# A change to a kernel

A Trainium2 kernel in Tile. Each change is traced through the code before it is run; then its result is given, and at the end why.

## The inputs

From the reference program:

~~~python
D_MODEL = 1024
BATCH = 1
SEQ = 256
DEPTH = 2
CHUNK = 64
Q_BLOCK = 128
D_FF = 2816
NORM_EPS = 1e-6
A_HEADS = 4
A_QK_DIM = 64
A_V_DIM = 2 * A_QK_DIM
A_WIDTH = A_HEADS * A_V_DIM
A_COLS = 3 * A_WIDTH
B_HEAD_DIM = 64
B_WIDTH = D_MODEL - A_WIDTH
B_HEADS = B_WIDTH // B_HEAD_DIM
B_DECAY_RANK = 64
B_A_RANK = 64
B_GATE_RANK = 128
B_VRES_RANK = 32
B_LN_EPS = 64e-5
B_COLS = 3 * B_WIDTH + B_DECAY_RANK + B_A_RANK + B_GATE_RANK
B_SPLITS = [B_WIDTH, 2 * B_WIDTH, 3 * B_WIDTH, 3 * B_WIDTH + B_DECAY_RANK,
            3 * B_WIDTH + B_DECAY_RANK + B_A_RANK]
EVEN_IN = A_COLS + B_COLS
C_HEADS = 4
C_QK_DIM = D_MODEL // C_HEADS
C_V_DIM = 2 * C_QK_DIM
C_QK_WIDTH = C_HEADS * C_QK_DIM
C_V_WIDTH = C_HEADS * C_V_DIM
ODD_IN = 2 * C_QK_WIDTH + 2 * C_V_WIDTH
N_EVEN = (DEPTH + 1) // 2
N_ODD = DEPTH // 2
kernel_name = 'hybrid_diffattn_rwkv7_retention_macaron'
~~~

The reference program's inputs, by name, type and shape:

~~~text
x: float32 [1, 256, 1024]
norms: float32 [2, 6, 1024]
ffn_wgu: float32 [2, 2, 1024, 5632]
ffn_wd: float32 [2, 2, 2816, 1024]
even_w_in: float32 [1, 1024, 3328]
even_w_out: float32 [1, 1024, 1024]
diff_lam: float32 [1, 4, 64]
diff_subln: float32 [1, 128]
rwkv_mu: float32 [1, 1792]
rwkv_vec: float32 [1, 7, 512]
rwkv_w_up: float32 [1, 64, 512]
rwkv_a_up: float32 [1, 64, 512]
rwkv_g_up: float32 [1, 128, 512]
rwkv_v0: float32 [0, 512]
rwkv_v_down: float32 [0, 512, 32]
rwkv_v_up: float32 [0, 32, 512]
odd_w_in: float32 [1, 1024, 6144]
odd_w_out: float32 [1, 2048, 1024]
~~~

## The kernel

This version passes the check below. Parts that the changes do not touch are left out, as marked.

~~~python
import math
from contextlib import ExitStack
import numpy as np
import concourse.bass as bass
import concourse.tile as tile
from concourse import mybir
F32 = mybir.dt.float32
F32R = mybir.dt.float32r
BF16 = mybir.dt.bfloat16
AF = mybir.ActivationFunctionType
ALU = mybir.AluOpType
AX = mybir.AxisListType
PSUM = bass.MemoryType.PSUM
P = 128
D = 1024
# ... lines 16 to 18 left out
EPS = 1e-6
LN_EPS = 64e-5
# ... lines 21 to 24 left out
LAG = 3
U_FFN, U_EVEN, U_ODD = 3 * NCH, 17, 32
PLAN = [("ffn", 0, 0), ("even", 0, 0), ("ffn", 0, 1), ("ffn", 1, 0), ("odd", 1, 0), ("ffn", 1, 1)]
SIZES = {"ffn": U_FFN, "even": U_EVEN, "odd": U_ODD}
def _columns(spec):
    at, n = {}, 0
    for name, w in spec:
        at[name] = (n, n + w)
# ... lines 33 to 41 left out
PR, PR_N = _columns(
    [("gpre", 6 * 8), ("mu_k", 4), ("mu_r", 4), ("mu_s", 3), ("k_k", 4), ("k_a", 4), ("r_k", 8)]
)
def _constants():
# ... lines 46 to 69 left out
    put("dist", np.where(j // 64 <= i // 64, -np.abs(i - j).astype(f), f(-1e30)))
    put("ind", np.arange(2)[None, :] == p // 64)
    co = np.zeros((P, 4, 2, P), np.float64)
    for h in range(4):
        lg = math.log(1.0 - 2.0 ** (-5.0 - h))
        jj, ii = np.arange(P)[:, None], np.arange(P)[None, :]
        co[:, h, 0] = np.exp(lg * (128 + ii - jj))
        co[:, h, 1] = np.where(jj // 64 <= ii // 64, np.exp(lg * np.abs(ii - jj)), 0.0)
    co = (co / 16.0).astype(f).reshape(P, CO_N)
    return c0, ce, co
def _layout(inputs):
    a = {n: np.asarray(v) for n, v in inputs.items()}
    f = np.float32
    def cols(w, k_tiles=4):
        k, n = w.shape
        return w.reshape(-1, k_tiles, P, n).transpose(0, 2, 1, 3).reshape(-1, P, k_tiles * n)
    def ffn(l, j):
        gu = a["ffn_wgu"][l, j].reshape(2, 4, P, 2, NCH, 256).transpose(4, 0, 2, 1, 3, 5).reshape(NCH, 2, P, 2048)
        dn = cols(a["ffn_wd"][l, j], 2)
        out = []
        for c in range(NCH):
            out += [gu[c, 0], gu[c, 1]]
            if c:
                out.append(dn[c - 1])
        return out + [dn[NCH - 1]]
    def even():
# ... lines 96 to 105 stand in the diff
        def ch(c):
            return list(cols(w[:, c : c + 512]))
        for c in range(2):
            out += ch(c * 512) + ch(1024 + c * 512)
        for h in range(4):
            out += ch(2048 + h * 512) + ch(4096 + h * 512)
            if h:
                out += wo[2 * h - 2 : 2 * h]
        return out + wo[6:8]
    units = []
    for kind, l, j in PLAN:
        units += ffn(l, j) if kind == "ffn" else even() if kind == "even" else odd()
    wts = np.ascontiguousarray(np.stack(units))
    par = np.zeros((P, PR_N), f)
    def put(name, v):
        s, e = PR[name]
        par[: v.shape[0], s:e] = v
# ... lines 123 to 127 left out
    s, _ = PR["mu_s"]
# ... lines 129 to 134 left out
    s, _ = PR["r_k"]
# ... lines 136 to 141 left out
    ups = np.zeros((P, 3, 512), f)
    ups[:64, 0] = a["rwkv_w_up"][0]
    ups[64, 0] = w0
    ups[:64, 1] = a["rwkv_a_up"][0]
    ups[64, 1] = a0
    ups[:, 2] = a["rwkv_g_up"][0]
    c0, ce, co = _constants()
    return {
        "x": np.ascontiguousarray(a["x"].reshape(SEQ, D)),
        "wts": wts,
        "par": par,
        "rows": np.ascontiguousarray(rows),
        "ups": ups,
# ... lines 155 to 159 left out
class Trunk:
    def __init__(self, ctx, tc, io, out, plan):
        self.tc, self.nc, self.io, self.out, self.plan = tc, tc.nc, io, out, plan
        nc = self.nc
        pool = lambda *a, **k: ctx.enter_context(tc.tile_pool(*a, **k))
# ... lines 165 to 173 stand in the diff
        self.mhalf = self.sb.tile([P, 4], F32, name="mhalf")
        self.x = []
        for b in range(2):
            t = self.sb.tile([P, D], F32, name=f"x{b}")
            nc.scalar.dma_start(out=t, in_=io["x"][b * P : (b + 1) * P, :])
            self.x.append(t)
            if b == 0:
                nc.scalar.dma_start(out=self.ident, in_=io["c0"])
                nc.scalar.dma_start(out=self.par, in_=io["par"])
        nc.vector.memset(self.mhalf, -0.5)
        self.gp = {}
        self.n_units = sum(SIZES[s[0]] for s in plan)
        self.pos = [0, 0]
        self.raws, self.split, self.n_dma, self.n_split = {}, {}, 0, 0
    def col(self, name, i=0, rows=P):
        s = PR[name][0] + i
        return self.par[:rows, s : s + 1]
    def t2(self, name, n=512):
        t = self.sb.tile([P, 516], F32, tag="t2", name=name, bufs=5)
# ... lines 193 to 202 stand in the diff
        nc = self.nc
        lim = min(2 * self.n_units, 2 * min(self.pos) + NW)
        while self.n_split < lim:
            while self.n_dma < min(2 * self.n_units, self.n_split + NRAW):
                i = self.n_dma
                r = self.raw_p.tile([P, 1024], F32, tag="raw", name="raw")
# ... lines 209 to 212 left out
            r = self.raws.pop(i)
            h = self.w_p.tile([P, 1024], F32R, tag="wh", name="wh")
            l = self.w_p.tile([P, 1024], F32R, tag="wl", name="wl")
            nc.scalar.copy(out=h, in_=r)
            nc.vector.tensor_tensor(out=l, in0=r, in1=h.bitcast(F32), op=ALU.subtract)
            self.split.setdefault(i // 2, []).append((h, l))
            self.n_split += 1
    def proj(self, ps, u, first, last, xT, width=512):
        w = self.split[u]
        xh, xl = xT
        n = 2048 // width
        k0 = 0 if first else 8 - n
        mm = self.nc.tensor.matmul
        for i in range(n):
            h, l = w[2 * i // n]
            c = slice(i % (n // 2) * width, (i % (n // 2) + 1) * width)
            kt = k0 + i
            mm(ps[:, :width], lhsT=xh[:, kt, :], rhs=h[:, c], start=first and i == 0, stop=False)
            mm(ps[:, :width], lhsT=xh[:, kt, :], rhs=l[:, c], start=False, stop=False)
            mm(ps[:, :width], lhsT=xl[:, kt, :], rhs=h[:, c], start=False, stop=last and i == n - 1)
    def outp(self, acc, u, hT, first, last):
        w = self.split[u]
        hh, hl = hT
        mm = self.nc.tensor.matmul
        for n in range(2):
            for t in range(2):
# ... lines 239 to 241 left out
                mm(acc[n], lhsT=hh[:, tt], rhs=wh[:, c], start=first and t == 0, stop=False)
                mm(acc[n], lhsT=hh[:, tt], rhs=wl[:, c], start=False, stop=False)
                mm(acc[n], lhsT=hl[:, tt], rhs=wh[:, c], start=False, stop=last and t == 1)
    def turn(self, b, src):
        nc = self.nc
        tp = self.tp()
        for t in range(2):
            nc.tensor.transpose(tp[:, t * P : (t + 1) * P], src[:, t * P : (t + 1) * P], self.ident)
        hh = self.sb.tile([P, 256], F32R, tag=f"hh{b}", name="hh", bufs=2)
        hl = self.sb.tile([P, 256], F32R, tag=f"hl{b}", name="hl", bufs=2)
        nc.scalar.copy(out=hh, in_=tp[:, :256])
        nc.vector.tensor_tensor(out=hl, in0=tp[:, :256], in1=hh.bitcast(F32), op=ALU.subtract)
        return hh, hl
    def power(self, v, eps, n=1, name="rs"):
        s = self.small(n, "pw_in")
        r = self.small(n, name, bufs=6)
# ... lines 258 to 263 stand in the diff
        xl = self.sb.tile([P, 8, P], F32R, tag=f"xl{b}", name="xl")
        for q in range(2):
            tp = self.tp()
            for i in range(4):
                kt = q * 4 + i
                nc.tensor.transpose(tp[:, i * P : (i + 1) * P], x[:, kt * P : (kt + 1) * P], self.ident)
            for i in range(4):
                kt = q * 4 + i
                g = self.col("gpre", gi * 8 + kt)
                t = tp[:, i * P : (i + 1) * P]
                nc.scalar.mul(out=xh[:, kt, :], in_=t, mul=g)
# ... lines 275 to 284 stand in the diff
            self.row(t, R_GPOST + i * D, D)
            self.gp = {i: t}
        return self.gp[i]
    def post(self, b, acc, gi, half):
        nc, x = self.nc, self.x[b]
        s = 2.0 if half else 1.0
        gp = self.gpost(gi)
# ... lines 292 to 310 stand in the diff
                out=x[:, c], in0=yg[q], scalar=rs[:, 0:1], in1=x[:, c], op0=ALU.mult, op1=ALU.add
            )
    def ffn(self, b, u, l, j):
        nc = self.nc
        gi = l * 3 + 2 * j
        xT, rs = self.pre(b, gi)
        self.gpost(gi)
# ... lines 318 to 324 stand in the diff
            if c:
                hT[c - 1] = self.turn(b, hs.pop(c - 1))
            self.proj(ps, u, False, True, xT)
            u += 1
            t = self.t2("sgh")
            sg, h = t[:, :256], t[:, 256:]
            nc.scalar.activation(out=sg, in_=ps[:, :256], func=AF.Silu, scale=rs[:, 0:1])
            nc.vector.scalar_tensor_tensor(
                out=h, in0=ps[:, 256:], scalar=rs[:, 0:1], in1=sg, op0=ALU.mult, op1=ALU.mult
            )
            hs[c] = h
# ... lines 336 to 342 stand in the diff
        self.outp(acc, u, self.turn(b, hs.pop(NCH - 1)), False, True)
        self.post(b, acc, gi, True)
        yield
    def odd(self, b, u, l, j):
        nc, mx = self.nc, self.mix
        gi = l * 3 + 1
        xT, rs = self.pre(b, gi)
# ... lines 350 to 353 left out
            self.shared["dec"] = t
        dec = self.shared["dec"]
# ... lines 356 to 362 stand in the diff
            self.proj(ps, u, False, True, xT)
            u += 1
            yield ps
        def turned(ps, name, bufs=1):
            z = self.t2("z")
            nc.scalar.mul(out=z, in_=ps, mul=rs[:, 0:1])
            tp = self.tp()
            for i in range(4):
                nc.tensor.transpose(tp[:, i * P : (i + 1) * P], z[:, i * P : (i + 1) * P], self.ident)
            t = mx.tile([P, 4, P], F32, tag=name, name=name, bufs=bufs)
            nc.vector.tensor_copy(out=t.rearrange("p a b -> p (a b)"), in_=tp)
            return t
        for c in range(2):
            for ps in chunk():
                yield
            qT = turned(ps, f"qT{b}")
            for ps in chunk():
                yield
            kT = turned(ps, f"kT{b}", 2)
            self.shared[f"kT{b}{c}"] = kT
            keys = [self.shared[f"kT{kb}{c}"] for kb in range(b + 1)]
            sp = self.tp("sp")
            for h in range(2):
                for kb in range(b + 1):
                    o = (h * (b + 1) + kb) * P
                    for i in range(2):
                        nc.tensor.matmul(
                            sp[:, o : o + P], lhsT=keys[kb][:, 2 * h + i, :], rhs=qT[:, 2 * h + i, :],
# ... lines 391 to 393 left out
            nc.vector.tensor_tensor(
                out=sT[:, 2 * c : 2 * c + 2].rearrange("p h k i -> p (h k) i"),
                in0=sp[:, :n].rearrange("p (a i) -> p a i", i=P),
# ... lines 397 to 399 left out
        acc = None
        ms = {}
# ... lines 402 to 408 stand in the diff
                u += 1
                if h == 3 and i == 1:
                    self.post(b, acc, gi, False)
                yield
        for h in range(4):
            for ps in chunk():
                yield
            v = mx.tile([P, 512], F32, tag=f"v{b}", name="v", bufs=3 - b)
            nc.scalar.mul(out=v, in_=ps, mul=rs[:, 0:1])
            self.shared[f"v{b}{h}"] = v
            yp = self.tp("yp")
# ... lines 420 to 427 stand in the diff
            for ps in chunk():
                yield
            sg = self.t2("sg")
            nc.scalar.activation(out=sg, in_=ps, func=AF.Silu, scale=rs[:, 0:1])
            m = mx.tile([P, 512], F32, tag=f"m{b}", name="m", bufs=2)
            nc.vector.tensor_tensor(out=m, in0=sg, in1=y, op=ALU.mult)
            ms[h] = m
            if h:
                yield from out(h - 1)
        yield from out(3)
    def even(self, b, u, l, j):
        nc, mx, io = self.nc, self.mix, self.io
        gi = l * 3 + 1
        xT, rs = self.pre(b, gi)
        self.gpost(gi)
        S = self.shared
        if not S:
            self.even_setup()
        mm, V = nc.tensor.matmul, nc.vector
        ce = lambda name: S["ce"][:, CE[name][0] : CE[name][1]]
# ... lines 448 to 454 stand in the diff
            self.proj(ps, u, False, True, xT)
            u += 1
            yield ps
        def scaled(ps, t):
            nc.scalar.mul(out=t, in_=ps, mul=rs[:, 0:1])
            return t
        def transposes(z, n):
            tp = self.tp()
            for i in range(n):
                nc.tensor.transpose(tp[:, i * P : (i + 1) * P], z[:, i * P : (i + 1) * P], self.ident)
            return tp
        def shifted(parts, name):
            zm = T2("zm", 516).rearrange("p (a t) -> p a t", a=4)
            if b:
                first = S[f"last_{name}"]
            else:
                last = S[f"last_{name}"] = mx.tile([P, 4], F32, name=f"last_{name}")
            for src, mu, omu, dst, i in parts:
                r = src.shape[0]
                nc.scalar.mul(out=zm[:r, i, 1:], in_=src, mul=mu)
                if b:
                    V.tensor_copy(out=zm[:r, i, 0:1], in_=first[:r, i : i + 1])
                else:
                    V.memset(zm[:r, i, 0:1], 0.0)
                    V.tensor_copy(out=last[:r, i : i + 1], in_=zm[:r, i, P : P + 1])
# ... lines 480 to 486 stand in the diff
        scaled(ps[:, :256], z[:, :256])
        tp = self.tp()
        nc.tensor.transpose(tp[:64, 0:P], z[:, 0:64], self.ident)
        nc.tensor.transpose(tp[:64, P : 2 * P], z[:, 64:128], self.ident)
        nc.tensor.transpose(tp[:, 2 * P : 3 * P], z[:, 128:256], self.ident)
        low = T2("low")[:, : 3 * P].rearrange("p (a t) -> p a t", a=3)
        om = S["om"]
        shifted(
            [
                (tp[:64, 0:P], self.col("mu_s", 0, 64), om[:64, 8:9], low[:64, 0], 0),
                (tp[:64, P : 2 * P], self.col("mu_s", 1, 64), om[:64, 9:10], low[:64, 1], 1),
                (tp[:, 2 * P : 3 * P], self.col("mu_s", 2), om[:, 10:11], low[:, 2], 2),
            ],
            "s",
        )
        nc.scalar.activation(out=low[:64, 0], in_=low[:64, 0], func=AF.Tanh)
        V.memset(low[64:65, 0:2], 1.0)
        sxg = mx.tile([P, P], F32, tag=f"sxg{b}", name="sxg")
# ... lines 505 to 516 stand in the diff
        nc.scalar.activation(out=ta.rearrange("p a b -> p (a b)"), in_=pa, func=AF.Tanh, scale=0.5)
        yield
        def feature(name, mu, om_at):
            z = scaled(ps, T2("z"))
            tp = transposes(z, 4)
            d = mx.tile([P, 4, P], F32, tag=f"f{name}", name=f"f{name}")
            shifted(
                [
                    (tp[:, i * P : (i + 1) * P], self.col(mu, i), om[:, om_at + i : om_at + i + 1], d[:, i], i)
# ... lines 526 to 530 left out
        for ps in chunk():
            yield
        fk = feature("k", "mu_k", 0)
        for ps in chunk():
            yield
        fr = feature("r", "mu_r", 4)
        F = self.rwkv_features(b, fk, fr, th, ta)
        for i, ps in enumerate(chunk()):
            if i == 0:
                yield
# ... lines 541 to 586 stand in the diff
                self.post(b, acc, gi, False)
            yield
    def even_setup(self):
        nc, mx, S = self.nc, self.mix, self.shared
        V = nc.vector
        t = mx.tile([P, CE_N], F32, name="ce")
        nc.gpsimd.dma_start(out=t, in_=self.io["ce"])
        S["ce"] = t
        t = mx.tile([P, 3, 512], F32, name="ups")
        nc.gpsimd.dma_start(out=t, in_=self.io["ups"])
        S["ups"] = t
        S["muv"] = mx.tile([P, 512], F32, name="muv")
        self.row(S["muv"], R_MUV, 512)
        om = mx.tile([P, 20], F32, name="om")
        for name, at, n in (("mu_k", 0, 4), ("mu_r", 4, 4), ("mu_s", 8, 3)):
            s = PR[name][0]
            V.tensor_scalar(
                out=om[:, at : at + n], in0=self.par[:, s : s + n], scalar1=-1.0, scalar2=1.0, op0=ALU.mult, op1=ALU.add
            )
        s = PR["k_a"][0]
        V.tensor_scalar(out=om[:, 11:15], in0=self.par[:, s : s + 4], scalar1=0.5, scalar2=None, op0=ALU.mult)
        V.tensor_scalar(
            out=om[:, 15:19], in0=self.par[:, s : s + 4], scalar1=-0.5, scalar2=1.0, op0=ALU.mult, op1=ALU.add
        )
        S["om"] = om
        S["akT"] = mx.tile([P, 4, 2 * P], F32, name="akT")
        sub = mx.tile([P, P], F32, name="sub")
        self.row(sub, R_SUB, P)
        V.tensor_scalar(out=sub, in0=sub, scalar1=1.0 - LAM_INIT, scalar2=None, op0=ALU.mult)
        S["sub"] = sub
        lv = self.t2("lv")[:, :256]
        self.row(lv, R_LAM, 256)
        pr = self.t2("lp")[:, :128]
        l2 = self.small(2, "l2", 1)
# ... lines 621 to 624 left out
        V.tensor_reduce(out=l2, in_=pr.rearrange("p (a c) -> p a c", a=2), axis=AX.X, op=ALU.add)
        nc.scalar.activation(out=l2, in_=l2, func=AF.Exp)
        nl = mx.tile([P, 1], F32, name="nl")
        V.scalar_tensor_tensor(
# ... lines 629 to 646 stand in the diff
            for m in range(2):
                V.scalar_tensor_tensor(
                    out=s[:, m], in0=sp[m][:, :n], scalar=0.125 / slope, in1=dist, op0=ALU.mult, op1=ALU.add
                )
            mxv = self.small(2, "mx")
            V.tensor_reduce(out=mxv, in_=s, axis=AX.X, op=ALU.max)
            V.tensor_scalar(out=mxv, in0=mxv, scalar1=-slope, scalar2=None, op0=ALU.mult)
            sm = self.small(2, "sm")
            for m in range(2):
                nc.scalar.activation(
                    out=s[:, m], in_=s[:, m], func=AF.Exp, scale=slope, bias=mxv[:, m : m + 1],
                    accum_out=sm[:, m : m + 1],
                )
            ri = self.small(2, "ri")
            V.reciprocal(out=ri, in_=sm)
            V.tensor_tensor(out=ri[:, 1:2], in0=ri[:, 1:2], in1=S["nl"], op=ALU.mult)
            V.tensor_scalar(out=s[:, 1], in0=s[:, 1], scalar1=ri[:, 1:2], scalar2=None, op0=ALU.mult)
            V.scalar_tensor_tensor(
                out=s[:, 0], in0=s[:, 0], scalar=ri[:, 0:1], in1=s[:, 1], op0=ALU.mult, op1=ALU.add
            )
# ... lines 667 to 688 stand in the diff
        ce = lambda name: S["ce"][:, CE[name][0] : CE[name][1]]
        om = S["om"]
        ar = mx.tile([P, 4, 2, P], F32, tag=f"ar{b}", name="ar")
        be = mx.tile([P, 4, P], F32, tag=f"be{b}", name="be")
        ka = mx.tile([P, 4, P], F32, tag=f"ka{b}", name="ka")
        ends = mx.tile([P, 2, 4], F32, tag=f"ends{b}", name="ends")
        nd = mx.tile([P, 8], F32, tag=f"nd{b}", name="nd")
# ... lines 696 to 702 stand in the diff
            wx = mx.tile([P, 2, P + 1], F32, tag="wx", name="wx")
            wi = mx.tile([P, 2, P + 1], F32, tag="wi", name="wi")
            A.activation(out=wx, in_=pc, func=AF.Exp, scale=-KW)
            A.activation(out=wi, in_=pc, func=AF.Exp, scale=KW)
            kk = mx.tile([P, 2, P], F32, tag="kk", name="kk")
            for i in range(2):
                t = 2 * g + i
                V.tensor_scalar(out=kk[:, i], in0=fk[:, t], scalar1=self.col("k_k", t), scalar2=None, op0=ALU.mult)
            V.scalar_tensor_tensor(out=be[:, T], in0=ta[:, T], scalar=1.0, in1=kk, op0=ALU.add, op1=ALU.mult)
            V.tensor_tensor(out=be[:, T], in0=be[:, T], in1=wi[:, :, 1:], op=ALU.mult)
            V.tensor_tensor(out=ar[:, T, 0], in0=kk, in1=wx[:, :, :P], op=ALU.mult)
            for i in range(2):
                t = 2 * g + i
                V.tensor_scalar(
                    out=ta[:, t], in0=ta[:, t], scalar1=om[:, 11 + t : 12 + t], scalar2=om[:, 15 + t : 16 + t],
                    op0=ALU.mult, op1=ALU.add,
                )
            V.tensor_tensor(out=ta[:, T], in0=ta[:, T], in1=fk[:, T], op=ALU.mult)
            V.tensor_tensor(out=ka[:, T], in0=ta[:, T], in1=wi[:, :, 1:], op=ALU.mult)
            V.tensor_tensor(out=ar[:, T, 1], in0=fr[:, T], in1=wx[:, :, 1:], op=ALU.mult)
            nc.gpsimd.tensor_tensor(out=fr[:, T], in0=fr[:, T], in1=ta[:, T], op=ALU.mult)
# ... lines 724 to 730 stand in the diff
                mm(pn[:, 4 + 2 * i : 6 + 2 * i], lhsT=fr[:, 2 * g + i], rhs=self.par[:, s : s + 2], start=True, stop=True)
            n = nd[:, 4 * g : 4 * g + 4]
            V.tensor_scalar(out=n, in0=pn[:, 0:4], scalar1=1e-24, scalar2=-2.0, op0=ALU.max, op1=ALU.mult)
            V.reciprocal(out=n, in_=n)
            V.tensor_copy(out=bon[:, 4 * g : 4 * g + 4], in_=pn[:, 4:8])
        return ar, be, ka, ends, nd, bon
    def rwkv(self, b, g, F, v, sxg, mr):
# ... lines 738 to 746 stand in the diff
        halves = (lo, hi)
        vh = lambda h: v[:, (4 * g + h) * 64 : (4 * g + h + 1) * 64]
        ar, be, ka = (t[:, 2 * g : 2 * g + 2] for t in F[:3])
        ends = F[3]
        nd, bon = (t[:, 4 * g : 4 * g + 4] for t in F[4:])
        pl = pair("pl", 64)
# ... lines 753 to 757 left out
        for h in range(4):
            V.scalar_tensor_tensor(
                out=ln[:, h], in0=pl[h % 2][:, h // 2], scalar=nd[:, h : h + 1], in1=ce("sl"),
                op0=ALU.mult, op1=ALU.mult,
# ... lines 762 to 768 stand in the diff
        A.copy(out=nt, in_=pt)
        xx, yy, pp = h4("xx"), h4("yy"), h4("pp")
        V.tensor_tensor(out=xx, in0=ln, in1=m4("m1"), op=ALU.mult)
        V.tensor_tensor(out=xx, in0=xx, in1=m4("eye"), op=ALU.add)
        V.transpose(out=yy, in_=xx)
        yield
        def gram(lhs, rhs, mask, name):
            t = h4("gram", P, 3)
            p = pair(name, P)
# ... lines 778 to 780 left out
            for h in range(2):
                V.tensor_tensor(
                    out=t[:, h::2], in0=p[h], in1=mask[:, None, :].to_broadcast([P, 2, P]), op=ALU.mult
# ... lines 784 to 795 stand in the diff
            V.tensor_tensor(out=yy, in0=p2, in1=yy, op=ALU.add)
            if b2 < 32:
# ... lines 798 to 800 left out
            if b2 == 16:
                nf = mx.tile([64, 4, 64], F32, tag="nf", name="nf", bufs=2)
                po = pair("po", 64)
# ... lines 804 to 806 left out
                for h in range(2):
                    A.copy(out=nf[:, h::2], in_=po[h][lo])
            yield
        s0 = None
        if b:
            sc = self.small(2, "sc")
            V.tensor_tensor(
                out=sc, in0=S["ends0"][:, 1, 2 * g : 2 * g + 2], in1=ends[:, 0, 2 * g : 2 * g + 2], op=ALU.mult
            )
            s0 = mx.tile([P, 2, 64], F32, tag="s0", name="s0", bufs=2)
            V.tensor_tensor(out=s0, in0=S[f"st{g}"], in1=bc4(sc), op=ALU.mult)
        R, Z = h4("R"), h4("ln")
        pr = pair("pr", 64)
# ... lines 820 to 822 left out
            if b:
                mm(pr[h % 2][:, i], lhsT=ar[r, i, 0], rhs=s0[r, i], start=False, stop=True)
# ... lines 825 to 836 stand in the diff
            V.scalar_tensor_tensor(
# ... lines 838 to 844 stand in the diff
        yield
# ... lines 846 to 858 stand in the diff
                mm(pst[r, i], lhsT=bt[:, 2 + i, r], rhs=vh(h), start=False, stop=True)
            A.copy(out=st, in_=pst)
            S[f"st{g}"] = st
            S["ends0"] = ends
        gk = gram(ka, ar[:, :, 1], ce("mk")[:, P:], "pk")
        gb = gram(be, ar[:, :, 1], ce("mk")[:, P:], "pg")
        py = pair("py", 64)
# ... lines 866 to 871 left out
        yield
        mean = self.small(4, "mean")
        for h in range(2):
            V.tensor_reduce(out=mean[:, h::2], in_=py[h], axis=AX.X, op=ALU.add)
        V.tensor_scalar(out=mean, in0=mean, scalar1=1.0 / 64, scalar2=None, op0=ALU.mult)
# ... lines 877 to 880 left out
        A.activation(out=sq, in_=yc, func=AF.Square, scale=0.125)
        var = self.small(4, "var")
        V.tensor_reduce(out=var, in_=sq, axis=AX.X, op=ALU.add)
        r4 = self.power(var, LN_EPS, 4, "r4")
        lnp = mx.tile([P, 2, 256], F32, tag="lnp", name="lnp")
# ... lines 886 to 889 left out
        V.tensor_tensor(out=yc, in0=yc, in1=bc4(r4), op=ALU.mult)
        bv = h4("R")
        nc.gpsimd.tensor_tensor(out=bv, in0=v4, in1=bc4(bon), op=ALU.mult)
# ... lines 893 to 899 stand in the diff
        )
        yield
    def block(self, b):
        u = 0
        for kind, l, j in self.plan:
# ... lines 905 to 946 stand in the diff
    arrays = {f"in_{n}_dram": v for n, v in _layout(inputs).items()}
    nc = _bacc.Bacc("TRN2", target_bir_lowering=False, num_devices=1)
    io = {
        n[3:-5]: nc.dram_tensor(n, v.shape, mybir.dt.from_np(v.dtype), kind="ExternalInput").ap()
        for n, v in arrays.items()
    }
    out = nc.dram_tensor("out_0_dram", (SEQ, D), F32, kind="ExternalOutput").ap()
# ... lines 954 to 956 left out
    return r.results[0]["out_0_dram"].reshape(1, SEQ, D)
~~~

## The check

Each version is built for the chip and then run in the instruction-level simulator with its race detector on. The run must end, and the outputs must be finite and agree with the reference within bounds. A version can fail by a data race, a semaphore race, a deadlock, NaN or inf, wrong values, a read of memory that it has not written, or a refusal by the build. The simulator fills memory that was never written with NaN and refuses most reads of bytes that still belong to an earlier tile. Tile gives a tile its slot at its first write; tiles of one tag take their slots in the order in which the code first writes them, while other ready work may be reordered; a deadlock over slots is found when the kernel is built.

## Change 1, to the kernel above

~~~diff
--- before.py
+++ after.py
@@ -96,10 +96,9 @@
         w, out = a["even_w_in"][0], []
         b0 = 1536
         out += list(cols(np.concatenate([w[:, b0 + 1536 :]], axis=1), 8))
-        for c in (b0 + 512, b0, b0 + 1024, 0, 512, 1024):
+        for c in (b0 + 512, b0, b0 + 1024, 512, 1024, 0):
             out += list(cols(w[:, c : c + 512]))
-        wo = list(cols(a["even_w_out"][0], 2))
-        return out + wo[2:] + wo[:2]
+        return out + list(cols(a["even_w_out"][0], 2))
     def odd():
         w, out = a["odd_w_in"][0], []
         wo = list(cols(a["odd_w_out"][0], 2))
@@ -165,9 +164,7 @@
         self.sb = pool(name="sb", bufs=1)
         self.raw_p = pool(name="raw", bufs=NRAW)
         self.w_p = pool(name="wsp", bufs=NW)
-        self.ac_p = pool(name="ac", bufs=4, space=PSUM)
-        self.mm_p = pool(name="mm", bufs=2, space=PSUM)
-        self.tp_p = pool(name="tp", bufs=2, space=PSUM)
+        self.ps_p = pool(name="ps", bufs=2, space=PSUM)
         self.mix = None
         self.ident = self.sb.tile([P, P], F32, name="ident")
         self.par = self.sb.tile([P, PR_N], F32, name="par")
@@ -193,10 +190,10 @@
         return t if n > 512 else t[:, :n]
     def small(self, n, name, bufs=4):
         return self.sb.tile([P, n], F32, tag=name, name=name, bufs=bufs)
-    def ac(self, name="ac"):
-        return self.ac_p.tile([P, 512], F32, tag="ac", name=name)
+    def ps(self, tag, name="ps"):
+        return self.ps_p.tile([P, 512], F32, tag=tag, name=name)
     def tp(self, name="tp"):
-        return self.tp_p.tile([P, 512], F32, tag="tp", name=name)
+        return self.ps("tp", name)
     def row(self, tile_ap, start, n):
         self.nc.gpsimd.dma_start(out=tile_ap, in_=self.io["rows"][start : start + n].partition_broadcast(P))
     def pump(self):
@@ -258,6 +255,17 @@
         self.nc.vector.tensor_scalar(out=s, in0=v, scalar1=eps, scalar2=None, op0=ALU.add)
         self.nc.gpsimd.tensor_tensor(out=r, in0=s, in1=self.mhalf[:, :n], op=ALU.pow)
         return r
+    def power2(self, v, eps, name):
+        s = self.small(1, "ssv")
+        r = self.small(1, name)
+        self.nc.vector.scalar_tensor_tensor(
+            out=s, in0=v[:, 0:1], scalar=eps, in1=v[:, 1:2], op0=ALU.add, op1=ALU.add
+        )
+        self.nc.gpsimd.tensor_tensor(out=r, in0=s, in1=self.mhalf[:, :1], op=ALU.pow)
+        return r
+    def sumsq(self, v, scale, out):
+        junk = self.sb.tile([P, 512], BF16, tag="junk", name="junk")
+        self.nc.scalar.activation(out=junk[:, : v.shape[1]], in_=v, func=AF.Square, scale=scale, accum_out=out)
     def pre(self, b, gi):
         nc, x = self.nc, self.x[b]
         xh = self.sb.tile([P, 8, P], F32R, tag=f"xh{b}", name="xh")
@@ -275,10 +283,10 @@
                 nc.vector.scalar_tensor_tensor(
                     out=xl[:, kt, :], in0=t, scalar=g, in1=xh[:, kt, :].bitcast(F32), op0=ALU.mult, op1=ALU.subtract
                 )
-        ss = self.small(1, "ss")
-        junk = self.sb.tile([P, D], BF16, tag="junk", name="junk")
-        nc.scalar.activation(out=junk, in_=x, func=AF.Square, scale=1.0 / 32, accum_out=ss)
-        return (xh, xl), self.power(ss, EPS, name=f"rs{b}")
+        ss = self.small(2, "ss2")
+        for q in range(2):
+            self.sumsq(x[:, q * 512 : q * 512 + 512], 1.0 / 32, ss[:, q : q + 1])
+        return (xh, xl), self.power2(ss, EPS, f"rs{b}")
     def gpost(self, i):
         if i not in self.gp:
             t = self.sb.tile([P, D], F32, tag="gpost", name="gpost")
@@ -292,19 +300,11 @@
         ss = self.small(2, "ss2")
         yg = []
         for q in range(2):
-            junk = self.sb.tile([P, D], BF16, tag="junk", name="junk")
-            nc.scalar.activation(
-                out=junk[:, :512], in_=acc[q], func=AF.Square, scale=s / 32, accum_out=ss[:, q : q + 1]
-            )
+            self.sumsq(acc[q], s / 32, ss[:, q : q + 1])
             y = self.t2("yg")
             nc.vector.tensor_tensor(out=y, in0=acc[q], in1=gp[:, q * 512 : q * 512 + 512], op=ALU.mult)
             yg.append(y)
-        v = self.small(1, "ssv")
-        rs = self.small(1, "rsp")
-        nc.vector.scalar_tensor_tensor(
-            out=v, in0=ss[:, 0:1], scalar=EPS * s * s, in1=ss[:, 1:2], op0=ALU.add, op1=ALU.add
-        )
-        nc.gpsimd.tensor_tensor(out=rs, in0=v, in1=self.mhalf[:, :1], op=ALU.pow)
+        rs = self.power2(ss, EPS * s * s, "rsp")
         for q in range(2):
             c = slice(q * 512, q * 512 + 512)
             nc.vector.scalar_tensor_tensor(
@@ -318,7 +318,7 @@
         acc = None
         hs, hT = {}, {}
         for c in range(NCH):
-            ps = self.mm_p.tile([P, 512], F32, tag="mm", name="mm")
+            ps = self.ps("mm")
             self.proj(ps, u, True, False, xT)
             u += 1
             yield
@@ -336,7 +336,7 @@
             yield
             if c:
                 if acc is None:
-                    acc = [self.ac("acc") for _ in range(2)]
+                    acc = [self.ps(f"ac{b}") for _ in range(2)]
                 self.outp(acc, u, hT.pop(c - 1), c == 1, False)
                 u += 1
                 yield
@@ -356,7 +356,7 @@
         sT = mx.tile([P, 4, 1 + b, P], F32, name=f"sT{b}")
         def chunk():
             nonlocal u
-            ps = self.mm_p.tile([P, 512], F32, tag="mm", name="mm")
+            ps = self.ps("mm")
             self.proj(ps, u, True, False, xT)
             u += 1
             yield ps
@@ -402,7 +402,7 @@
         def out(h):
             nonlocal u, acc
             if acc is None:
-                acc = [self.ac("acc") for _ in range(2)]
+                acc = [self.ps(f"ac{b}") for _ in range(2)]
             for i in range(2):
                 hT = self.turn(b, ms[h][:, i * 256 : i * 256 + 256])
                 self.outp(acc, u, hT, h == 0 and i == 0, h == 3 and i == 1)
@@ -420,8 +420,7 @@
             for kb in range(b + 1):
                 nc.tensor.matmul(yp, lhsT=sT[:, h, kb, :], rhs=self.shared[f"v{kb}{h}"], start=kb == 0, stop=kb == b)
             ss = self.small(1, "ss")
-            junk = self.sb.tile([P, D], BF16, tag="junk", name="junk")
-            nc.scalar.activation(out=junk[:, :512], in_=yp, func=AF.Square, scale=512.0 ** -0.5, accum_out=ss)
+            self.sumsq(yp, 512.0 ** -0.5, ss)
             ry = self.power(ss, EPS, name="ry")
             y = mx.tile([P, 512], F32, tag=f"y{b}", name="y")
             nc.vector.tensor_scalar(out=y, in0=yp, scalar1=ry[:, 0:1], scalar2=None, op0=ALU.mult)
@@ -448,7 +447,7 @@
         T2 = self.t2
         def chunk():
             nonlocal u
-            ps = self.mm_p.tile([P, 512], F32, tag="mm", name="mm")
+            ps = self.ps("mm")
             self.proj(ps, u, True, False, xT)
             u += 1
             yield ps
@@ -480,7 +479,7 @@
                 V.scalar_tensor_tensor(
                     out=dst, in0=src, scalar=omu, in1=zm[:r, i, :P], op0=ALU.mult, op1=ALU.add
                 )
-        ps = self.mm_p.tile([P, 512], F32, tag="mm", name="mm")
+        ps = self.ps("mm")
         self.proj(ps, u, True, True, xT, 256)
         u += 1
         z = T2("z")
@@ -505,12 +504,12 @@
         nc.scalar.activation(out=sxg, in_=low[:, 2], func=AF.Tanh, scale=0.5)
         V.tensor_scalar(out=sxg, in0=sxg, scalar1=0.5, scalar2=0.5, op0=ALU.mult, op1=ALU.add)
         ups = S["ups"]
-        pw = self.ac("pw")
+        pw = self.tp("pw")
         mm(pw, lhsT=low[:65, 0], rhs=ups[:65, 0], start=True, stop=True)
         th = mx.tile([P, 512], F32, tag="th", name="th")
         nc.scalar.activation(out=th, in_=pw, func=AF.Tanh, scale=0.5)
         V.tensor_scalar(out=th, in0=th, scalar1=1.0, scalar2=None, op0=ALU.add)
-        pa = self.ac("pa")
+        pa = self.tp("pa")
         for t in range(4):
             mm(pa[:, t * P : (t + 1) * P], lhsT=ups[:65, 1, t * P : (t + 1) * P], rhs=low[:65, 1], start=True, stop=True)
         ta = mx.tile([P, 4, P], F32, tag="ta", name="ta")
@@ -541,46 +540,47 @@
         z = scaled(ps, T2("z"))
         zv = T2("zv") if b else mx.tile([P, 512], F32, name="zv")
         V.tensor_tensor(out=zv, in0=z, in1=S["muv"], op=ALU.mult)
-        pv = self.ac("pv")
+        pv = self.tp("pv")
         mm(pv, lhsT=ce("smi"), rhs=zv, start=True, stop=not b)
         if b:
             mm(pv, lhsT=ce("last")[96:], rhs=S["zv0"][96:], start=False, stop=True)
         S[f"zv{b}"] = zv
         v = mx.tile([P, 512], F32, tag=f"rv{b}", name="rv")
         V.tensor_tensor(out=v, in0=pv, in1=z, op=ALU.add)
-        mr = self.sb.tile([P, 512], F32, tag=f"xl{b}", name="mr")
-        groups = [self.rwkv(b, g, F, v, sxg, mr) for g in range(2)]
-        while groups:
-            groups = [g for g in groups if next(g, "end") != "end"]
+        free = self.sb.tile([P, 2, 512], F32, tag=f"xl{b}", name="free")
+        mr, sbuf = free[:, 0], free[:, 1]
+        core = self.spawn(0, self.rwkv_both(b, F, v, sxg, mr))
         yield
         kT = S["akT"]
-        def turned(d, ps, scale=None):
+        def turned(d, ps):
             z = scaled(ps, T2("z"))
             tp = transposes(z, 4)
             nc.scalar.copy(out=d, in_=tp.rearrange("p (a b) -> p a b", a=4))
         for ps in chunk():
             yield
-        qT = T2("qT").rearrange("p (a b) -> p a b", a=4)
-        turned(qT, ps)
+        turned(kT[:, :, b * P : (b + 1) * P], ps)
         for ps in chunk():
             yield
-        turned(kT[:, :, b * P : (b + 1) * P], ps)
+        av = mx.tile([P, 512], F32, tag=f"av{b}", name="av")
+        scaled(ps, av)
+        S[f"av{b}"] = av
         for i, ps in enumerate(chunk()):
             if i == 0:
                 yield
-        av = mx.tile([P, 512], F32, tag=f"av{b}", name="av")
-        scaled(ps, av)
-        S[f"av{b}"] = av
-        ma = self.sb.tile([P, 8, P], F32, tag=f"xh{b}", name="ma")
-        self.attention(b, qT, kT, ma)
+        mq = self.sb.tile([P, 8, P], F32, tag=f"xh{b}", name="mq")
+        ma, qT = mq[:, 0:4], mq[:, 4:8]
+        turned(qT, ps)
+        att = self.spawn(1, self.attention(b, qT, kT, ma, sbuf))
         yield
         acc = None
         ma = ma.rearrange("p a b -> p (a b)")
-        for i, m in enumerate((mr, mr, ma, ma)):
+        for i, (m, job) in enumerate(((ma, att), (ma, att), (mr, core), (mr, core))):
+            while not job["done"]:
+                yield "wait"
             o = (i % 2) * 256
             hT = self.turn(b, m[:, o : o + 256])
             if acc is None:
-                acc = [self.ac("acc") for _ in range(2)]
+                acc = [self.ps(f"ac{b}") for _ in range(2)]
             self.outp(acc, u, hT, i == 0, i == 3)
             u += 1
             if i == 3:
@@ -629,18 +629,17 @@
             out=nl, in0=l2[:, 1:2], scalar=-LAM_INIT, in1=l2[:, 0:1], op0=ALU.add, op1=ALU.subtract
         )
         S["nl"] = nl
-    def attention(self, b, qT, kT, ma):
+    def attention(self, b, qT, kT, ma, sbuf):
         nc, mx, S = self.nc, self.mix, self.shared
         V, mm = nc.vector, nc.tensor.matmul
         n = (b + 1) * P
         d0 = CE["dist"][0] + 256 - n
         dist = S["ce"][:, d0 : d0 + n]
-        o = ma[:, 4:8]
         ss = self.small(4, "ss4")
+        s = sbuf.rearrange("p (m k) -> p m k", m=2)[:, :, :n]
         for h in range(4):
             slope = 4.0 ** -(h + 1)
-            s = self.t2("s").rearrange("p (m k) -> p m k", m=2)[:, :, :n]
-            sp = [self.tp("sp") for _ in range(2)]
+            sp = [self.ps(f"ac{b}", "sp") for _ in range(2)]
             for m in range(2):
                 r = slice(m * 64, m * 64 + 64)
                 mm(sp[m][:, :n], lhsT=qT[r, h, :], rhs=kT[r, h, :n], start=True, stop=True)
@@ -667,22 +666,22 @@
             tp = self.tp()
             for i in range(b + 1):
                 nc.tensor.transpose(tp[:, i * P : (i + 1) * P], s[:, 0, i * P : (i + 1) * P], self.ident)
-            pT = self.t2("pT")[:, :256].rearrange("p (a b) -> p a b", a=2)
+            pT = mx.tile([P, 2, P], F32, tag="pT", name="pT")
             nc.scalar.copy(out=pT.rearrange("p a b -> p (a b)")[:, :n], in_=tp[:, :n])
             op = self.tp("op")
             for i in range(b + 1):
                 mm(op[:, :P], lhsT=pT[:, i], rhs=S[f"av{i}"][:, h * P : (h + 1) * P], start=i == 0, stop=i == b)
-            junk = self.sb.tile([P, D], BF16, tag="junk", name="junk")
-            nc.scalar.copy(out=o[:, h], in_=op[:, :P])
-            nc.scalar.activation(
-                out=junk[:, :P], in_=op[:, :P], func=AF.Square, scale=P ** -0.5, accum_out=ss[:, h : h + 1]
-            )
+            nc.scalar.copy(out=ma[:, h], in_=op[:, :P])
+            self.sumsq(op[:, :P], P ** -0.5, ss[:, h : h + 1])
+            yield
         r4 = self.power(ss, EPS, 4, "r4")
-        V.tensor_tensor(out=o, in0=o, in1=r4[:, :, None].to_broadcast([P, 4, P]), op=ALU.mult)
-        nc.gpsimd.tensor_tensor(
-            out=ma[:, 0:4], in0=o,
-            in1=S["sub"][:, None, :].to_broadcast([P, 4, P]), op=ALU.mult,
-        )
+        V.tensor_tensor(out=ma, in0=ma, in1=r4[:, :, None].to_broadcast([P, 4, P]), op=ALU.mult)
+        nc.gpsimd.tensor_tensor(out=ma, in0=ma, in1=S["sub"][:, None, :].to_broadcast([P, 4, P]), op=ALU.mult)
+    def rwkv_both(self, b, F, v, sxg, mr):
+        groups = [self.rwkv(b, g, F, v, sxg, mr) for g in range(2)]
+        while groups:
+            groups = [g for g in groups if next(g, "end") != "end"]
+            yield
     def rwkv_features(self, b, fk, fr, th, ta):
         nc, mx, S = self.nc, self.mix, self.shared
         V, mm, A = nc.vector, nc.tensor.matmul, nc.scalar
@@ -696,7 +695,7 @@
         bon = mx.tile([P, 8], F32, tag=f"bon{b}", name="bon")
         for g in range(2):
             T = slice(2 * g, 2 * g + 2)
-            pc = self.ac("pc")[:, : 2 * (P + 1)].rearrange("p (a t) -> p a t", a=2)
+            pc = self.tp("pc")[:, : 2 * (P + 1)].rearrange("p (a t) -> p a t", a=2)
             for i in range(2):
                 t = 2 * g + i
                 mm(pc[:, i], lhsT=th[:, t * P : (t + 1) * P], rhs=ce("ucum"), start=True, stop=True)
@@ -724,7 +723,7 @@
             V.tensor_copy(out=ends[:, 0, T], in_=wi[:, :, 0])
             V.tensor_copy(out=ends[:, 1, T], in_=wx[:, :, P])
             A.activation(out=kk, in_=kk, func=AF.Square)
-            pn = self.ac("pn")
+            pn = self.tp("pn")
             for i in range(2):
                 s = PR["r_k"][0] + 2 * (2 * g + i)
                 mm(pn[:, 2 * i : 2 * i + 2], lhsT=kk[:, i], rhs=ce("ind"), start=True, stop=True)
@@ -738,9 +737,10 @@
         nc, mx, S = self.nc, self.mix, self.shared
         V, mm, A = nc.vector, nc.tensor.matmul, nc.scalar
         ce = lambda name: S["ce"][:, CE[name][0] : CE[name][1]]
+        ac = lambda name: self.ps(("ac1", "mm")[b], name)
         h4 = lambda tag, n=64, bufs=2: mx.tile([P, 4, n], F32, tag=tag, name=tag, bufs=bufs)
         q4 = lambda ap: ap[:, :256].rearrange("p (h c) -> p h c", h=4)
-        pair = lambda name, n: [self.ac(name)[:, : 2 * n].rearrange("p (h c) -> p h c", h=2) for _ in range(2)]
+        pair = lambda name, n: [ac(name)[:, : 2 * n].rearrange("p (h c) -> p h c", h=2) for _ in range(2)]
         m4 = lambda name: ce(name)[:, None, :].to_broadcast([P, 4, 64])
         bc4 = lambda ap: ap[:, :, None].to_broadcast([P, ap.shape[1], 64])
         lo, hi = slice(0, 64), slice(64, 128)
@@ -762,7 +762,7 @@
             )
         yield
         nt = h4("nt")
-        pt = q4(self.ac("pt"))
+        pt = q4(ac("pt"))
         for h in range(4):
             for c in halves:
                 mm(pt[c, h], lhsT=ln[c, h], rhs=self.ident[c, c], start=True, stop=True)
@@ -784,12 +784,12 @@
                 )
             return t
         for b2 in (2, 4, 8, 16, 32):
-            p1 = q4(self.ac("p1"))
+            p1 = q4(ac("p1"))
             for h in range(4):
                 for c in halves:
                     mm(p1[c, h], lhsT=nt[c, h], rhs=xx[c, h], start=True, stop=True)
             V.tensor_tensor(out=pp, in0=p1, in1=m4(f"m{b2}"), op=ALU.mult)
-            p2 = q4(self.ac("p2"))
+            p2 = q4(ac("p2"))
             for h in range(4):
                 for c in halves:
                     mm(p2[c, h], lhsT=pp[c, h], rhs=yy[c, h], start=True, stop=True)
@@ -825,12 +825,12 @@
         for h in range(2):
             V.tensor_tensor(out=R[:, h::2], in0=pr[h], in1=bc4(nd[:, h::2]), op=ALU.mult)
         yield
-        pz = q4(self.ac("pz"))
+        pz = q4(ac("pz"))
         for h in range(4):
             mm(pz[lo, h], lhsT=yy[lo, h], rhs=R[lo, h], start=True, stop=True)
         A.copy(out=Z[lo], in_=pz[lo])
         yield
-        pf = q4(self.ac("pf"))
+        pf = q4(ac("pf"))
         for h in range(4):
             mm(pf[hi, h], lhsT=nf[:, h], rhs=Z[lo, h], start=True, stop=True)
         for h in range(4):
@@ -838,7 +838,7 @@
                 out=R[hi, h], in0=pf[hi, h], scalar=nd[hi, h : h + 1], in1=R[hi, h], op0=ALU.mult, op1=ALU.add
             )
         yield
-        pz = q4(self.ac("pz"))
+        pz = q4(ac("pz"))
         for h in range(4):
             mm(pz[hi, h], lhsT=yy[hi, h], rhs=R[hi, h], start=True, stop=True)
         A.copy(out=Z[hi], in_=pz[hi])
@@ -846,13 +846,13 @@
         if not b:
             st = mx.tile([P, 2, 64], F32, tag=f"st{g}", name="st")
             bt = h4("gram", P, 3)
-            pt = self.ac("pt")
+            pt = ac("pt")
             for n, src in enumerate((be, ka)):
                 for i in range(2):
                     o = (2 * n + i) * P
                     nc.tensor.transpose(pt[:, o : o + P], src[:, i], self.ident)
             A.copy(out=bt.rearrange("p a b -> p (a b)"), in_=pt)
-            pst = self.ac("pst")[:, :P].rearrange("p (a c) -> p a c", a=2)
+            pst = ac("pst")[:, :P].rearrange("p (a c) -> p a c", a=2)
             for h in range(4):
                 r, i = halves[h % 2], h // 2
                 mm(pst[r, i], lhsT=bt[:, i, r], rhs=Z[:, h], start=True, stop=False)
@@ -893,7 +893,7 @@
         nc.gpsimd.tensor_tensor(out=bv, in0=bv, in1=l4[:, 1], op=ALU.add)
         V.tensor_tensor(out=yc, in0=yc, in1=l4[:, 0], op=ALU.mult)
         V.tensor_tensor(out=yc, in0=yc, in1=bv, op=ALU.add)
-        pgt = self.ac("pgt")
+        pgt = ac("pgt")
         mm(pgt[:, :256], lhsT=sxg, rhs=S["ups"][:, 2, g * 256 : g * 256 + 256], start=True, stop=True)
         V.tensor_tensor(
             out=mr[:, g * 256 : g * 256 + 256], in0=pgt[:, :256], in1=yc.rearrange("p h c -> p (h c)"), op=ALU.mult
@@ -905,42 +905,71 @@
             yield from getattr(self, kind)(b, u, l, j)
             u += SIZES[kind]
         self.nc.sync.dma_start(out=self.out[b * P : (b + 1) * P, :], in_=self.x[b])
+    def spawn(self, lane, gen):
+        job = {"gen": gen, "done": False}
+        self.lanes[lane].append(job)
+        return job
+    def step_lanes(self):
+        for lane in self.lanes:
+            if lane:
+                try:
+                    next(lane[0]["gen"])
+                except StopIteration:
+                    lane.pop(0)["done"] = True
     def run(self):
-        bounds, n = [], 0
+        bounds, n = {}, 0
         for s in self.plan:
+            bounds[n] = s[0]
             n += SIZES[s[0]]
-            bounds.append(n)
-        starts = [0] + bounds[:-1]
+        ends = {n: None}
+        for at in bounds:
+            if at:
+                ends[at] = None
+        starts = list(bounds)
+        n_u = n
         gens, done, pos = [self.block(0), self.block(1)], [False, False], self.pos
+        self.lanes = [[], []]
+        waits = [False, False]
+        after_even = {at + SIZES["even"] for at, kind in bounds.items() if kind == "even"}
+        def ready(b):
+            if done[b] or waits[b]:
+                return False
+            if b == 1:
+                return pos[1] < pos[0] or done[0]
+            ahead = pos[0] - pos[1]
+            if pos[0] in ends and pos[0] not in after_even and ahead:
+                return False
+            return ahead < min(LAG, 1 + pos[0] // 6)
         while not all(done):
             self.pump()
-            lag = min(LAG, 1 + pos[0] // 6)
-            if done[0]:
-                b = 1
-            elif pos[1] < pos[0] and (pos[0] - pos[1] >= lag or pos[0] in bounds):
-                b = 1
-            else:
-                b = 0
-            if pos[b] in starts:
-                kind = self.plan[starts.index(pos[b])][0]
+            order = (0, 1) if ready(0) else (1,) if ready(1) else ()
+            if not order:
+                waits = [False, False]
+                order = (0, 1) if ready(0) else (1,) if ready(1) else ()
+                self.step_lanes()
+            b = order[0]
+            if pos[b] in bounds:
+                kind = bounds[pos[b]]
                 if kind != "ffn" and self.mix is None:
-                    self.mix = self.tc.tile_pool(name=f"mix_{kind}", bufs=1)
-                    self.mix_cm, self.mix = self.mix, self.mix.__enter__()
+                    self.mix_cm = self.tc.tile_pool(name=f"mix_{kind}", bufs=1)
+                    self.mix = self.mix_cm.__enter__()
                     self.shared = {}
-                elif kind == "ffn" and b == 0 and self.mix is not None:
+            try:
+                if next(gens[b]) == "wait":
+                    waits[b] = True
+                    continue
+                pos[b] += 1
+                waits = [False, False]
+                self.step_lanes()
+                if self.mix is not None and b == 1 and bounds.get(pos[1], "ffn") == "ffn" and pos[1] in ends:
                     self.mix_cm.__exit__(None, None, None)
                     self.mix = None
-            try:
-                next(gens[b])
-                pos[b] += 1
             except StopIteration:
                 done[b] = True
 def trunk_body(tc, io, out, plan=PLAN):
     with ExitStack() as ctx:
         t = Trunk(ctx, tc, io, out, plan)
         t.run()
-        if t.mix is not None:
-            t.mix_cm.__exit__(None, None, None)
 def kernel(**inputs):
     import concourse.bacc as _bacc
     from concourse.bass_utils import run_bass_kernel_spmd as _run
~~~

### Trace

1. The hunks, in order.
   - `_layout.even`: the A columns go from (0, 512, 1024) to (512, 1024, 0), and `wo` is taken in natural order.
   - Pools: `ac` (4), `mm` (2) and `tp` (2) become one pool with `bufs=2` per tag, the tags being `tp`, `mm`, `ac0`, `ac1`.
   - `ac()` is removed and `ps(tag)` added.
   - `power2` and `sumsq` are added; `junk` shrinks to [P,512] BF16; `pre` sums squares in two halves.
   - `post`, `ffn` and `odd` use the new helpers and tags.
   - `even`: `pw`, `pa`, `pv` move to tag `tp`; `mr` and the score buffer share one tile of tag `xl{b}`; `ma` and `qT` share one of `xh{b}`; the order becomes k, v, q, then `ma` output before `mr` output.
   - `attention` and `rwkv_both` become lane generators; `sp` goes to `ac{b}`, and `pT` to the mix pool.
   - `rwkv_features`: `pc`, `pn` move to `tp`.
   - `rwkv`: all its PSUM tiles go to `ac1` (b=0) or `mm` (b=1).
   - `run`: lanes, `waits`, a new `ready`, and a new point for closing the mix pool.

2. Layout. Is the weight order the one consumed? `turned(kT...)` uses the first chunk, `av` the second, `qT` the third: columns 512, 1024, 0. The output loop takes `(ma, ma, mr, mr)`. The old code took `mr, mr, ma, ma` against `wo[2:] + wo[:2]`, so `wo[0:2]` belongs to `ma`. The two sides match.

3. PSUM space. Four tags × 2 slots × one 2 KiB bank = 8 banks, exactly the 8 banks per partition. It fits.

4. Norms. `pre` with scale 1/32 on two halves of 512 sums to the mean over 1024; `power2` adds `eps` once. In `post`, `EPS * s * s` is unchanged. `sumsq` writes at most 512 columns of `junk`. ScalarE reads PSUM and GpSimd touches only SBUF (`s`, `mhalf`, `r`). The operands are legal.

5. Scheduling at entry to even. `U_FFN` is 33: `SIZES["ffn"] = 3 * NCH`, and D_FF 2816 / 256 gives NCH = 11. At position 33, `pos[0] in ends and ... and ahead` holds block 0 until block 1 is also at 33. Then `ahead < min(3, 1 + 33 // 6) = 3` lets block 0 take relative steps 0, 1, 2. At ahead = 3, block 1 takes step 0, then block 0 takes step 3, and so on alternately.

6. What those steps emit.
   - b0 step 0: a `tp` for the three transposes, then `pw` and `pa` (tag `tp`), then `th` and `ta` in the mix pool. Both are first tiles of their tags, so their slots are free.
   - b0 steps 1, 2: the two halves of the k chunk; `feature("k", ...)` has not run, since the loop yields after the second half.
   - b1 step 0: a `tp`, then `pw` and `pa` again, then `th` and `ta` again.
   - b0 step 3: `feature("k", "mu_k", 0)`, which opens with `tp = transposes(z, 4)`, then the r chunk begins.
   - b0 step 5: `feature("r", ...)` and `rwkv_features`.

7. How many slots have `th` and `ta`? `th = mx.tile([P, 512], F32, tag="th", name="th")` gives no `bufs`, and the pool is `tile_pool(name=f"mix_{kind}", bufs=1)`: one slot. The same holds for `ta`. Neither tag carries `b`. Block 0's `th` is read by `mm(pc[:, i], lhsT=th[...])` and its `ta` by the `be` line, both in `rwkv_features`, at b0 step 5. Block 1's `th` and `ta` cannot get a slot before those reads are done.

8. What does block 1 hold meanwhile? `pw` is drained only by `activation(out=th, in_=pw, ...)`, `pa` only by `activation(out=ta..., in_=pa, ...)`. Both drains wait on step 7. So `pw`(b1) and `pa`(b1) each keep a bank of tag `tp`, and that tag has two slots.

9. What does block 0 need to get to `rwkv_features`? `fk` from `feature("k")`, whose transposes write a new `tp` tile. In code order that tile follows `pw`(b1) and `pa`(b1), and tiles of one tag are first written in code order, so it cannot slip ahead. It needs one of those two banks back.
   The ring: `feature("k")` b0 → bank of `pw`/`pa` b1 → slot of `th`/`ta` b0 → reads in `rwkv_features` b0 → `pc`, also in tag `tp` and later in order, and `fk` → `feature("k")` b0. Reordering other ready work opens no link, since each link is a slot or data dependence.

10. Did the earlier code have this ring? There `pw` and `pa` came from `ac` with four slots, while `feature` used `tp` from its own pool. Two `ac` slots held by block 1 left two for `pc` and `pn`, so block 0 reached its reads and released `th` and `ta`. The old lag, also 3, gave the same interleaving. Sharing `tp` closes the ring.

11. Can `pw`(b1) be absent when the ring forms? Suppose `pw`(b1) is delayed: `feature("k")` must still wait for it and `pa`(b1) in the tag order. Both blocked or both held, the outcome is the same.

12. Lanes, briefly. `core0` is spawned at b0 step 6. Each `rwkv` has 13 printed yields, so `rwkv_both` needs 15 lane steps. By the alternation, `core0` ends after b1 step 11, before `acc` of block 1 takes both `ac1` slots at step 13. The lane is a queue, so `core1` starts after `core0`, once b1 step 12 has been emitted; its `mm` tiles then meet no open chunk of block 1.

13. `core1` against block 0's next ffn: a `mm` tile there stays open over a yield while the `py` pair needs two `mm` slots. Whether that closes a ring depends on `NW`, whose line is left out, so nothing is claimed from it.

14. Mix pool close. It closes when block 1 reaches a boundary before an ffn or the end; the jobs must be done for block 1 to pass the `mr` units. `rwkv` takes `self.mix` at its first step, when the even pool is open. No premature release shows.

15. Weighing. The layout, norms, lanes and pool close hold. Steps 6 to 9 form a slot cycle between tags `tp`, `th` and `ta`, fixed by code order and independent of timing. It arises while slots are assigned, before any value is computed. The forecast is a deadlock over slots, found at build.

Verdict before the run: it deadlocks (chance of passing: 6 in 100).

### Result

The version deadlocked.

~~~text
DeadlockException: Deadlock detected!
Tile lnp_3054 (needed by I-3055, InstDMACopy from kernel.py::198) is waiting for a slot of tag 'lnp' (without tag= or offset=, a tile's tag is its name) of pool 'mix_even' (bufs=1); all of that tag's slots are held by lnp_3027.
Tile gpost_3948 (needed by I-3949, InstDMACopy from kernel.py::198) is waiting for a slot of tag 'gpost' (without tag= or offset=, a tile's tag is its name) of pool 'sb' (bufs=1); all of that tag's slots are held by gpost_1709.
Tile th_1910 (needed by I-1911, InstActivation from kernel.py::510) is waiting for a slot of tag 'th' (without tag= or offset=, a tile's tag is its name) of pool 'mix_even' (bufs=1); all of that tag's slots are held by th_1789.
Tile tp_1934 (needed by I-1935, InstMatmult from kernel.py::463) is waiting for a slot of tag 'tp' (without tag= or offset=, a tile's tag is its name) of pool 'ps' (bufs=2); all of that tag's slots are held by pa_1913, pw_1908.
Tile ta_1918 (needed by I-1919, InstActivation from kernel.py::516) is waiting for a slot of tag 'ta' (without tag= or offset=, a tile's tag is its name) of pool 'mix_even' (bufs=1); all of that tag's slots are held by ta_1797.
Tile ps_2124 (needed by I-2125, InstMatmult from kernel.py::227) is waiting for a slot of tag 'mm' of pool 'ps' (bufs=2); all of that tag's slots are held by ps_1958, ps_1971.
Tile wh_2173 (needed by I-2175, InstTensorCopy from kernel.py::213) is waiting for a slot of tag 'wh' (without tag= or offset=, a tile's tag is its name) of pool 'wsp' (bufs=8); all of that tag's slots are held by wh_1659, wh_1665, wh_1922, wh_1928, wh_1986, wh_1992, wh_2022, wh_2028.
Tile raw_2177 (needed by I-2178, InstDMACopy from kernel.py::206) is waiting for a slot of tag 'raw' (without tag= or offset=, a tile's tag is its name) of pool 'raw' (bufs=3); all of that tag's slots are held by raw_2020, raw_2026, raw_2171.
[cut]
~~~

## Trying a fix

Steps 6 to 9 found this: `pw_1908` and `pa_1913` hold both `tp` slots, so `tp_1934` of `feature("k", ...)` cannot start, while `th_1910` and `ta_1918` wait for `th_1789` and `ta_1797`. Moving `pw` and `pa` to tag `ac{b}` leaves `tp` to block 0 and needs no SBUF.

~~~diff
--- before.py
+++ after.py
@@ -505,10 +505,10 @@
         V.tensor_scalar(out=sxg, in0=sxg, scalar1=0.5, scalar2=0.5, op0=ALU.mult, op1=ALU.add)
         ups = S["ups"]
-        pw = self.tp("pw")
+        pw = self.ps(f"ac{b}", "pw")
         mm(pw, lhsT=low[:65, 0], rhs=ups[:65, 0], start=True, stop=True)
         th = mx.tile([P, 512], F32, tag="th", name="th")
         nc.scalar.activation(out=th, in_=pw, func=AF.Tanh, scale=0.5)
         V.tensor_scalar(out=th, in0=th, scalar1=1.0, scalar2=None, op0=ALU.add)
-        pa = self.tp("pa")
+        pa = self.ps(f"ac{b}", "pa")
         for t in range(4):
             mm(pa[:, t * P : (t + 1) * P], lhsT=ups[:65, 1, t * P : (t + 1) * P], rhs=low[:65, 1], start=True, stop=True)
~~~

Block 1 may now hold both `ac1` slots while block 0 reaches `rwkv_features` through `tp` and frees `th` and `ta`. The previous `acc` of each block comes earlier in its tag, and `core0` is spawned only at b0 step 6. PSUM stays at eight banks. The remaining risk is a hidden second ring: `py` holds two slots across a yield, and `core1` shares `mm` with an open ffn chunk of block 0. Chance of passing: 77 in 100.

The patched version passed the check.

The pass confirms that the ring through `tp` was the fault and that no second ring stops the build; the patched version was not run on a chip. The patch cures it, but the first `ac1` tile of `core0` now queues behind block 1's `pw` and `pa`. Tags `th{b}` and `ta{b}` are another, untested place, at more SBUF. The words "leaves `tp` to block 0" say too much: block 1's step 0 still takes one `tp` for its three transposes, and its later steps take more.

## Why change 1 failed

A bank whose only reader writes a one-slot tile stays taken until that slot's earlier tile is released, and tiles of one tag are first written in code order. That order is given in the statement of the check.

Before the change, `pw` and `pa` came from the four-slot `ac` pool and the transposes of `feature` from the separate `tp` pool, so block 1's `pw` and `pa` could not keep block 0 from `rwkv_features`.

On a chip. The build stops while the instructions are being ordered, so no program exists and nothing reaches a chip.

The trace in hindsight. Steps 6 to 9 decided it. The message settles step 11's alternative: `pw` and `pa` of block 1 were held, not delayed.

Step 6 is inexact in "which opens with `tp = transposes(z, 4)`": `feature` first runs `z = scaled(ps, T2("z"))`, which takes no `tp` slot.

Step 12 is false in "has 13 printed yields": nine `yield` statements are printed, and the one in the `b2` loop runs five times, which gives 13 executed. Its 15 lane steps and the end after block 1's step 11 recount correctly from the printed lines.

Step 13 left the open `mm` tile across a `yield` undecided because the line of `NW` is left out. The first result did not settle it as a separate fault; the patched version keeps those `mm` lines and passed, so no such ring stops its build.

To carry over. When tiles are moved onto a shared tag, check each tile that stays taken until its reader gets a slot of another tag that other work still holds. Walk the code order to see whether that other work, before it frees the slot, still needs a later tile of the shared tag, and whether the shared tag has a slot left for it.
